# Last feed-forward stage: new chunk split and lean weight preparation; final down projection with residual preloaded into PSUM for odd row tiles

A Trainium2 kernel in Tile, reviewed for correctness before it was run.

## The reference

~~~python
import jax, jax.numpy as jnp
from jax import lax
import numpy as np
D_MODEL = 1024
BATCH = 1
SEQ = 512
DEPTH = 2
DEC_BATCH = 8
DEC_SEQ = 16
PAST_LEN = 256
CHUNK = 64
N_PREV_CHUNKS = 8
WINDOW = N_PREV_CHUNKS * CHUNK
BAND = (N_PREV_CHUNKS + 1) * CHUNK
N_HEADS = 8
HEAD_DIM = 64
ATTN_W = N_HEADS * HEAD_DIM
CONV_W = 512
CONV_K = 3
REL_CLIP = 128
N_REL = 2 * REL_CLIP + 1
D_FF = 2816
EPS = 1e-6
NEG_INF = -1e30
IN_COLS = 3 * CONV_W + 3 * ATTN_W + 2 * D_MODEL
kernel_name = "hybrid_shortconv_chunkband_macaron_step"
def _rmsnorm(x, g):
    xf = x.astype(jnp.float32)
    y = xf * lax.rsqrt(jnp.mean(xf * xf, axis=-1, keepdims=True) + EPS)
    return y.astype(x.dtype) * g
def _swiglu(h, w_gu, w_down):
    gu = h @ w_gu
    g, u = jnp.split(gu, 2, axis=-1)
    return (jax.nn.silu(g) * u) @ w_down
def _short_conv(cb, cc, cv, conv_prev, w_conv):
    u = cc * cv
    up = jnp.concatenate([conv_prev, u], axis=1)
    t = u.shape[1]
    y = w_conv[0] * up[:, 0:t]
    for j in range(1, CONV_K):
        y = y + w_conv[j] * up[:, j:j + t]
    return cb * y, up[:, -(CONV_K - 1):]
def _band_attention(q, k, v, q_pos, k_pos, rel_bias):
    s = jnp.einsum('bqhd,bkhd->bhqk', q, k).astype(jnp.float32) * (HEAD_DIM ** -0.5)
    dist = q_pos[:, None] - k_pos[None, :]
    idx = jnp.clip(dist, -REL_CLIP, REL_CLIP) + REL_CLIP
    s = s + rel_bias[:, idx].astype(jnp.float32)[None]
    qc = jnp.floor_divide(q_pos, CHUNK)[:, None]
    kc = jnp.floor_divide(k_pos, CHUNK)[None, :]
    valid = (k_pos[None, :] >= 0) & (kc <= qc) & (kc >= qc - N_PREV_CHUNKS)
    s = jnp.where(valid[None, None], s, NEG_INF)
    p = jax.nn.softmax(s, axis=-1).astype(v.dtype)
    return jnp.einsum('bhqk,bkhd->bqhd', p, v)
def _prompt_attention(q, k, v, rel_bias):
    b, s, h, d = q.shape
    nc = s // CHUNK
    pad = N_PREV_CHUNKS * CHUNK
    kp = jnp.pad(k, ((0, 0), (pad, 0), (0, 0), (0, 0)))
    vp = jnp.pad(v, ((0, 0), (pad, 0), (0, 0), (0, 0)))
    def one_chunk(c):
        qs = c * CHUNK
        qb = lax.dynamic_slice_in_dim(q, qs, CHUNK, axis=1)
        kb = lax.dynamic_slice_in_dim(kp, qs, BAND, axis=1)
        vb = lax.dynamic_slice_in_dim(vp, qs, BAND, axis=1)
        q_pos = qs + jnp.arange(CHUNK, dtype=jnp.int32)
        k_pos = qs - pad + jnp.arange(BAND, dtype=jnp.int32)
        return _band_attention(qb, kb, vb, q_pos, k_pos, rel_bias)
    out = lax.map(one_chunk, jnp.arange(nc, dtype=jnp.int32))
    out = jnp.transpose(out, (1, 0, 2, 3, 4)).reshape(b, s, h, d)
    rows = min(WINDOW, s)
    return out, k[:, -rows:], v[:, -rows:]
def _sample_attention(q, k, v, ck, cv, rel_bias):
    t = q.shape[1]
    r = ck.shape[1]
    k_all = jnp.concatenate([ck, k], axis=1)
    v_all = jnp.concatenate([cv, v], axis=1)
    q_pos = PAST_LEN + jnp.arange(t, dtype=jnp.int32)
    k_pos = jnp.concatenate([PAST_LEN - r + jnp.arange(r, dtype=jnp.int32), q_pos])
    out = _band_attention(q, k_all, v_all, q_pos, k_pos, rel_bias)
    return out, k, v
def _mixer(h, conv_prev, attn_fn, w_in, b_gate, w_conv, w_conv_out, w_attn_out, w_o):
    b, t, _ = h.shape
    z = h @ w_in
    splits = [CONV_W, 2 * CONV_W, 3 * CONV_W, 3 * CONV_W + ATTN_W,
              3 * CONV_W + 2 * ATTN_W, 3 * CONV_W + 3 * ATTN_W]
    cb, cc, cv, q, k, v, g = jnp.split(z, splits, axis=-1)
    g = jax.nn.sigmoid(g + b_gate)
    g_conv, g_attn = jnp.split(g, 2, axis=-1)
    y_conv, conv_new = _short_conv(cb, cc, cv, conv_prev, w_conv)
    q = q.reshape(b, t, N_HEADS, HEAD_DIM)
    k = k.reshape(b, t, N_HEADS, HEAD_DIM)
    v = v.reshape(b, t, N_HEADS, HEAD_DIM)
    y_attn, k_new, v_new = attn_fn(q, k, v)
    y_attn = y_attn.reshape(b, t, ATTN_W)
    m = g_conv * (y_conv @ w_conv_out) + g_attn * (y_attn @ w_attn_out)
    return m @ w_o, conv_new, k_new, v_new
def setup_inputs(seed: int = 0) -> dict:
    key = jax.random.key(seed)
    ks = jax.random.split(key, 24)
    f32 = jnp.float32
    kv_rows = min(WINDOW, PAST_LEN)
    def nrm(k, shape, scale):
        return jax.random.normal(k, shape, f32) * scale
    def gain(k, shape):
        return 1.0 + 0.02 * jax.random.normal(k, shape, f32)
    return {
        "x_prompt": nrm(ks[0], (BATCH, SEQ, D_MODEL), 1.0),
        "x_sample": nrm(ks[1], (DEC_BATCH, DEC_SEQ, D_MODEL), 1.0),
        "cache_k": nrm(ks[2], (DEPTH, DEC_BATCH, kv_rows, N_HEADS, HEAD_DIM), 1.0),
        "cache_v": nrm(ks[3], (DEPTH, DEC_BATCH, kv_rows, N_HEADS, HEAD_DIM), 1.0),
        "state_conv": nrm(ks[4], (DEPTH, DEC_BATCH, CONV_K - 1, CONV_W), 1.0),
        "norm_ffn1": gain(ks[5], (DEPTH, D_MODEL)),
        "w_ffn1_gu": nrm(ks[6], (DEPTH, D_MODEL, 2 * D_FF), D_MODEL ** -0.5),
        "w_ffn1_down": nrm(ks[7], (DEPTH, D_FF, D_MODEL), D_FF ** -0.5),
        "norm_mix": gain(ks[8], (DEPTH, D_MODEL)),
        "w_in": nrm(ks[9], (DEPTH, D_MODEL, IN_COLS), D_MODEL ** -0.5),
        "b_gate": nrm(ks[10], (DEPTH, 2 * D_MODEL), 0.02),
        "w_conv": nrm(ks[11], (DEPTH, CONV_K, CONV_W), CONV_K ** -0.5),
        "rel_bias": nrm(ks[12], (DEPTH, N_HEADS, N_REL), 0.1),
        "w_conv_out": nrm(ks[13], (DEPTH, CONV_W, D_MODEL), CONV_W ** -0.5),
        "w_attn_out": nrm(ks[14], (DEPTH, ATTN_W, D_MODEL), ATTN_W ** -0.5),
        "w_o": nrm(ks[15], (DEPTH, D_MODEL, D_MODEL), D_MODEL ** -0.5),
        "norm_ffn2": gain(ks[16], (DEPTH, D_MODEL)),
        "w_ffn2_gu": nrm(ks[17], (DEPTH, D_MODEL, 2 * D_FF), D_MODEL ** -0.5),
        "w_ffn2_down": nrm(ks[18], (DEPTH, D_FF, D_MODEL), D_FF ** -0.5),
        "norm_final": gain(ks[19], (D_MODEL,)),
    }
def reference(x_prompt, x_sample, cache_k, cache_v, state_conv,
              norm_ffn1, w_ffn1_gu, w_ffn1_down, norm_mix, w_in, b_gate, w_conv,
              rel_bias, w_conv_out, w_attn_out, w_o, norm_ffn2, w_ffn2_gu, w_ffn2_down,
              norm_final):
    xp = x_prompt
    xs = x_sample
    conv_prev_p = jnp.zeros((xp.shape[0], CONV_K - 1, CONV_W), xp.dtype)
    kp_list, vp_list, cp_list = [], [], []
    ks_list, vs_list, cs_list = [], [], []
    for l in range(DEPTH):
        rb = rel_bias[l]
        xp = xp + 0.5 * _swiglu(_rmsnorm(xp, norm_ffn1[l]), w_ffn1_gu[l], w_ffn1_down[l])
        xs = xs + 0.5 * _swiglu(_rmsnorm(xs, norm_ffn1[l]), w_ffn1_gu[l], w_ffn1_down[l])
        mp, cnp, knp, vnp = _mixer(
            _rmsnorm(xp, norm_mix[l]), conv_prev_p,
            lambda q, k, v: _prompt_attention(q, k, v, rb),
            w_in[l], b_gate[l], w_conv[l], w_conv_out[l], w_attn_out[l], w_o[l])
        ck_l = cache_k[l]
        cv_l = cache_v[l]
        ms, cns, kns, vns = _mixer(
            _rmsnorm(xs, norm_mix[l]), state_conv[l],
            lambda q, k, v: _sample_attention(q, k, v, ck_l, cv_l, rb),
            w_in[l], b_gate[l], w_conv[l], w_conv_out[l], w_attn_out[l], w_o[l])
        xp = xp + mp
        xs = xs + ms
        xp = xp + 0.5 * _swiglu(_rmsnorm(xp, norm_ffn2[l]), w_ffn2_gu[l], w_ffn2_down[l])
        xs = xs + 0.5 * _swiglu(_rmsnorm(xs, norm_ffn2[l]), w_ffn2_gu[l], w_ffn2_down[l])
        kp_list.append(knp); vp_list.append(vnp); cp_list.append(cnp)
        ks_list.append(kns); vs_list.append(vns); cs_list.append(cns)
    y_prompt = _rmsnorm(xp, norm_final)
    y_sample = _rmsnorm(xs, norm_final)
    new_k_prompt = jnp.stack(kp_list, axis=0)
    new_v_prompt = jnp.stack(vp_list, axis=0)
    new_conv_prompt = jnp.stack(cp_list, axis=0)
    new_k_sample = jnp.stack(ks_list, axis=0)
    new_v_sample = jnp.stack(vs_list, axis=0)
    new_conv_sample = jnp.stack(cs_list, axis=0)
    return (y_prompt, y_sample, new_k_prompt, new_v_prompt, new_conv_prompt,
            new_k_sample, new_v_sample, new_conv_sample)
_drawn_inputs = setup_inputs
def setup_inputs(seed=0):
    import zlib
    import numpy as np
    out = dict(_drawn_inputs(seed))
    spreads = {}
    factors = {'norm_ffn1': 3.304,
     'b_gate': 29.241,
     'rel_bias': 20.466,
     'norm_ffn2': 5.412,
     'norm_final': 8.049}
    for name, (base, spread) in spreads.items():
        noise = np.random.default_rng([zlib.crc32(name.encode()), seed]).standard_normal(out[name].shape)
        drawn = base * np.exp(spread * noise) if base else spread * noise
        out[name] = __import__('jax').numpy.asarray(drawn.astype(out[name].dtype))
    for name, factor in factors.items():
        out[name] = (out[name] * factor).astype(out[name].dtype)
    return out
~~~

## The kernel before

This version passed the check below.

Parts that the change does not touch are left out, as marked.

~~~python
from contextlib import ExitStack
import numpy as np
import concourse.bass as bass
import concourse.tile as tile
from concourse import mybir
from concourse._compat import with_exitstack
from concourse.masks import make_identity
F32 = mybir.dt.float32
F32R = mybir.dt.float32r
AF = mybir.ActivationFunctionType
ALU = mybir.AluOpType
PSUM = bass.MemoryType.PSUM
P = 128
HP = P // 2
D = 1024
L = 2
SEQ = 512
NB = 8
TS = 16
T = SEQ + NB * TS
HT = T // 2
PAST = 256
H = 8
HD = 64
AW = H * HD
CW = 512
FF = 2816
KT = D // P
FT = FF // P
FH = FT // 2
CT = CW // P
CHUNK = 64
CLIP = 128
CH = 1024
EPS = 1e-6
NEG = -1e30
USEG = 2 + TS
NP = KT // 2
NT = T // P
FFNS = {"a0": ((4, 4, 4, 4, 4, 2), 4), "b0": ((2, 4, 4, 4, 8), 0),
        "a1": ((4, 4, 4, 4, 4, 2), 0), "b1": ((3, 4, 4, 4, 4, 3), 0)}
PARTS = slice(0, 3 * P), slice(3 * P, T)
TURNS = (
    ("r0d1", "g3e1", "g3e2", "g3e2", "g3e2"), ("g0e3", "g1e2", "g1e3", "g1e3", "g1e3"),
    ("g2e3", "g2e4", "g2e7", "g2e7", "g2e7"), ("g0e3", "g0e4", "g0e7", "g0e7", "g0e7"),
)
ROWS = (1, 2)
MARGIN = 2, 4
LEAN = {"a0": (1, 6)}
XT4, XN6, XT7, X21, X22, X11, XT5 = range(7)
UW = 2 + SEQ + NB * USEG
O_G1, O_GM, O_G2, O_GF = 0, L * KT, 2 * L * KT, 3 * L * KT
O_BG = O_GF + KT
O_WC = O_BG + L * 2 * KT
O_ST = O_WC + L * 3 * CT
NSM = O_ST + L * CT * NB * 2
def chunk_at(name, j):
    at = 0
    for n in FFNS[name][0]:
        if j < at + n:
            return at, n
        at += n
def by_seven(name, j):
    at, n = chunk_at(name, j)
    return n == 4 and at + n < FT
def ffn_order(name):
    chunks, plain = FFNS[name]
    out, held, j0 = [], [], 0
    for n in chunks:
        ms = list(range(KT)) if held else []
        step = max(2, -(-KT // n))
        for j in range(j0, j0 + n):
            out.append(("std" if j < plain else "gu", j))
            if ms and by_seven(name, held[0]):
                for _ in range((ROWS if n > 2 else (1, 1)).count(j - j0)):
                    out.append(("rows", (ms[:4], held)))
# ... lines 77 to 96 left out
def stages():
# ... lines 98 to 103 left out
    def ffn(name):
        held = 0
        for what, a in ffn_order(name):
# ... lines 107 to 119 left out
            else:
                held += sum(len(js) for _, js in a)
        plain(held)
    for l in range(L):
# ... lines 124 to 143 left out
def trunk(ctx: ExitStack, tc: tile.TileContext, xin, wst, small, pbias, samplebias, kcache, vcache,
          yout, ko, vo, co):
    nc = tc.nc
    PE, DVE, ACT, POOL, SP = nc.tensor, nc.vector, nc.scalar, nc.gpsimd, nc.sync
    cp = ctx.enter_context(tc.tile_pool(name="cp", bufs=1))
    xp = ctx.enter_context(tc.tile_pool(name="xp", bufs=1))
    hp = ctx.enter_context(tc.tile_pool(name="hp", bufs=KT))
    wp = ctx.enter_context(tc.tile_pool(name="wp", bufs=3))
    tp = ctx.enter_context(tc.tile_pool(name="tp", bufs=4))
    sp = ctx.enter_context(tc.tile_pool(name="sp", bufs=2))
    ps = ExitStack()
    banks = {}
    def layout(name, pairs):
        ps.close()
        banks.clear()
        for tag, n in (("acc", 2 * pairs), ("pr", 4 - 4 * pairs), ("att", 4)):
            if n:
                banks[tag] = ps.enter_context(
                    tc.tile_pool(name=f"{tag}{name}", bufs=n, space=PSUM, reuse_waits="tile"))
    ORDERED = {mybir.EngineType.PE, mybir.EngineType.DVE, mybir.EngineType.Activation}
    def acc(name):
        return banks["acc"].tile([P, 2, 512], F32, tag="acc", name=name)
    def att(name):
        return banks["att"].tile([P, 512], F32, tag="att", name=name)
    def pr(name):
        return banks["pr"].tile([P, 512], F32, tag="pr", name=name)
    def tmp(name):
        return tp.tile([P, UW], F32, tag="t", name=name)[:, :T]
# ... lines 172 to 192 left out
    for name, (_, units) in zip([f"{k}{l}" for l in range(L) for k in "amb"], stages()):
        ns = []
        for z in units:
            if z == "gu":
                ns.append(at)
            at += 2 if z in ("gu", "mix") else 1
        if name in LEAN:
            lean.update(ns[slice(*LEAN[name])])
    def lend(n):
        z = lent[n] = pool[0].tile([P, 2, HT], F32, tag="cap", name=f"lent{n}", bufs=6).rearrange(
# ... lines 203 to 205 left out
    def load(i):
        while len(raws) <= i:
            n = len(raws)
            if n in inner and n % 4 == 3:
                raw = pool[0].tile([P, CH], F32, tag="raw", name=f"raw{n}", bufs=1)
            else:
                raw = wp.tile([P, CH], F32, tag="raw", name=f"raw{n}", bufs=3)
# ... lines 213 to 220 left out
    def source(i):
        if i >= len(slabs):
            return None
        if i not in sources:
# ... lines 225 to 230 left out
            else:
                rb = load(n + 1)
                if arg == 1 and kind == "gu":
                    if n + 2 in lean:
                        lend(n + 2)
                    st = sums[n] = pool[0].tile([P, CH], F32, tag="s65", name=f"s65_{n}", bufs=1)
# ... lines 237 to 239 left out
                elif arg == 1:
                    flush()
                    st = sums[n] = spool[0].tile([P, CH // 2], F32, tag="s6", name=f"s6_{n}", bufs=1)
# ... lines 243 to 246 left out
                elif arg == 2:
                    if kind == "gu" and n not in lean:
                        add(ra[:, h1], ra[:, h1], rb[:, h1])
                    add(ra[:, h2], sums.pop(n)[:, h1], ra[:, h2])
# ... lines 251 to 255 left out
    def prep(i):
        if i < len(ready) or i >= len(slabs):
            return
        assert i == len(ready)
        parts = source(i)
        hi = wp.tile([P, CH], F32R, tag="whi", name=f"whi{i}", bufs=3)
        lo = wp.tile([P, CH], F32R, tag="wlo", name=f"wlo{i}", bufs=3)
# ... lines 263 to 274 left out
    def slab(hold=False):
        flush()
        i = used[0]
        used[0] += 1
        while len(ready) < min(i + 2, len(slabs)):
            prep(len(ready))
            flush()
        prep(i + 2)
        if not hold:
            flush()
        return ready[i], slabs[i]
    def ahead():
        source(len(ready))
    def begin():
        prep(used[0] + 2)
# ... lines 290 to 295 left out
    class Tiles:
        def __init__(self):
            self.cur = None
            self.at = self.n = 0
        def take(self):
            if self.at == self.n:
                self.cur, (kind, _, width) = slab(hold[0])
# ... lines 303 to 308 left out
    def soon():
        return tc.high_priority(offset=300)
    def multiply(ps, ws, xs, first, last):
        (wh, wl), (xh, xl) = ws, xs
        for j, (w, x) in enumerate(((wh, xh), (wh, xl), (wl, xh))):
            for a in range(2):
                PE.matmul(ps[:, a, :HT], w, x[a] if isinstance(x, tuple) else x[:, a * HT : (a + 1) * HT],
                          start=first and j == 0, stop=last and j == 2)
    def steps(ps, ops, at=()):
        n = len(ops)
        for k, (xh, xl) in enumerate(ops):
            if k in at:
                at[k]()
            multiply(ps, tiles.take(), (xh, xl), k == 0, k == n - 1)
            yield
    def product(ps, ops, at=()):
        for _ in steps(ps, ops, at):
            pass
    def block(ps, s, half, ops, ks, start, stop):
        for kp in ks:
            w = [z[:, (half * NP + kp) * P : (half * NP + kp + 1) * P] for z in s]
            xh, xl = ops(kp)
            for j, (a, b) in enumerate(((w[0], xh), (w[0], xl), (w[1], xh))):
                PE.matmul(ps, a, b, start=start and kp == 0 and j == 0,
                          stop=stop and kp == NP - 1 and j == 2, skip_group_check=True)
    sm = cp.tile([P, NSM], F32, name="sm")
    for c in (slice(O_G1, O_G1 + KT), slice(O_G1 + KT, NSM)):
        ACT.dma_start(sm[:, c], small[:, c])
    ident = cp.tile([P, P], F32, name="ident")
    make_identity(nc, ident)
    ones = cp.tile([P, 1], F32, name="ones")
    POOL.memset(ones, 1.0)
    fold = cp.tile([P, HP], F32, name="fold")
    POOL.tensor_tensor(out=fold, in0=ident[:, :HP], in1=ident[:, HP:], op=ALU.add)
    epst = cp.tile([P, 1], F32, name="epst")
    POOL.memset(epst, EPS)
    early = cp.tile([P, 1], F32, name="early")
    less, less1 = (cp.tile([P, n * KT], F32, name=f"less{n}") for n in (L, 1))
    for z, o in ((less, O_GM), (less1, O_G1)):
        POOL.tensor_scalar(out=z, in0=sm[:, o : o + z.shape[1]], scalar1=-1.0, scalar2=None, op0=ALU.mult)
    x = [xp.tile([P, T], F32, name=f"x{k}") for k in range(KT)]
    for k in range(KT):
        SP.dma_start(x[k], xin[:, k, :])
        if k == 0:
            raws.append(wp.tile([P, CH], F32, tag="raw", name="raw0", bufs=3))
# ... lines 354 to 356 left out
    def norm(name, goff, ssum, keep):
        out = []
        for k in range(KT):
            g = sm[:, goff + k : goff + k + 1]
            hi = hp.tile([P, T], F32R, tag="hhi", name=f"hhi{name}_{k}")
            lo = hp.tile([P, T], F32R, tag="hlo", name=f"hlo{name}_{k}")
            ACT.activation(hi, x[k], AF.Copy, scale=g)
            DVE.scalar_tensor_tensor(out=lo, in0=x[k], scalar=g, in1=hi.bitcast(F32),
                                     op0=ALU.mult, op1=ALU.subtract)
            out.append((hi, lo))
        for k in range(KT):
            if k == 0:
                ACT.activation(ssum, x[k], AF.Square)
            else:
                sq = tmp(f"sq{name}_{k}")
                ACT.activation(sq, x[k], AF.Square)
                DVE.tensor_tensor(out=ssum, in0=ssum, in1=sq, op=ALU.add)
        st = Stats(name, False)
        st.caps, st.rr = (keep.tile([P, T], F32, name=f"{n}{name}") for n in ("caps", "rr"))
# ... lines 376 to 382 left out
    class Stats:
        def __init__(self, name, halved=True):
            self.name, self.halved = name, halved
            self.s = sp.tile([P, NT], F32, tag="nrms", name=f"nrms{name}", bufs=3)
            self.r = sp.tile([P, NT], F32, tag="ninv", name=f"ninv{name}", bufs=2)
# ... lines 388 to 391 left out
        def column(self, out, parts, c, start=True, stop=True):
            for i, z in enumerate(parts):
                for o in range(0, P, 32):
                    t = c * P + o
                    if self.halved:
                        t = o // HP * z.shape[1] // 2 + c * HP + o % HP
                    PE.matmul(out[o : o + 32], z[:, t : t + 32], ones[:, 0:1],
                              start=start and i == 0, stop=stop and i == len(parts) - 1)
        def roots(self):
            ACT.activation(self.s, self.ps[:, :NT], AF.Sqrt, bias=epst[:, 0:1], scale=1.0 / D)
            DVE.reciprocal(self.r, self.s)
        def turn(self, out, r):
# ... lines 404 to 408 left out
        def rows(ps, turned):
            for i in range(2):
                q = slice(i * HP, (i + 1) * HP)
                PE.matmul(ps[i], ones[q].to_broadcast([HP, P]), turned[q, : ps[i].shape[1]], start=True, stop=True)
        def spread(self, ps, turned, out):
            self.rows(ps, turned)
# ... lines 415 to 420 left out
    class Expand(Stats):
        def __init__(self, fp, name, goff):
            super().__init__(name)
            self.fp, self.goff = fp, goff
            self.ssum = fp.tile([P, T], F32, tag="ssum", name=f"ssum{name}", bufs=1)
            self.rho = fp.tile([P, T], F32, tag="rho", name=f"rho{name}", bufs=1)
            self.ops, self.late = [], []
            self.sq = self.rest = None
            self.known = False
        def final(self, m, square=True):
            kp, odd = divmod(m, 2)
            n = f"{self.name}_{kp}"
            if not odd:
                self.E = self.fp.tile([P, 3, HT], F32, name=f"xe{n}", tag="even", bufs=1)
                hi = self.fp.tile([P, 7, HT], F32R, name=f"xhi{n}", tag=f"xhi{kp}")
                lo = self.fp.tile([P, 7, HT], F32R, name=f"xlo{n}", tag=f"xlo{kp}")
                self.ops.append((hi, lo))
            else:
                O = self.fp.tile([P, 5, HT], F32, name=f"xo{n}", tag="odd", bufs=1)
            E = self.E
# ... lines 441 to 445 left out
            B = O[:, 3:5] if odd else E[:, 0:3:2]
# ... lines 447 to 473 left out
        def plain(self, m):
# ... lines 475 to 485 left out
            hi, lo = (self.fp.tile([P, 7, HT], F32R, name=f"x{i}{n}", tag=f"x{i}{kp}") for i in ("hi", "lo"))
            self.ops.append((hi, lo))
            if kp % 2 == 0:
                self.side = [hp.tile([P, T], F32R, tag=f"h{i}", name=f"x2{i}{n}") for i in ("hi", "lo")]
# ... lines 490 to 496 left out
        def mixed(self, kp):
# ... lines 498 to 502 left out
            E = self.fp.tile([P, 3, HT], F32, name=f"xe{n}", tag="even", bufs=1)
# ... lines 504 to 512 left out
            O = self.fp.tile([P, 5, HT], F32, name=f"xo{n}", tag="odd", bufs=1)
# ... lines 514 to 552 left out
    def opening(fp, name, goff, n, pairs, tails):
# ... lines 554 to 556 left out
        whi, wlo = (wp.tile([P, CH], F32R, tag=f"w{t}", name=f"w{t}0", bufs=3) for t in ("hi", "lo"))
# ... lines 558 to 569 left out
        def out(i):
# ... lines 571 to 579 left out
            u = tmp(f"u{name}_{j}") if j > 1 else fp.tile([P, T], F32, tag="cap", name=f"u{name}_{j}", bufs=6)
# ... lines 581 to 668 left out
    def gate_up(fp, n, ex, first, tails, put, j, pair, later, at):
        pa, pb, pc = (att(f"p{i}{n}")[:, :HT] for i in "abc")
        def cap(name):
            return fp.tile([P, 2, HT], F32, tag="cap", name=f"{name}{n}", bufs=6)
# ... lines 673 to 783 left out
        def tail(weights=True):
# ... lines 785 to 787 left out
            hi = hp.tile([P, T], F32R, tag="hhi", name=f"ahi{n}")
            lo = hp.tile([P, T], F32R, tag="hlo", name=f"alo{n}")
# ... lines 790 to 799 left out
    class Pair:
# ... lines 801 to 803 left out
        def product(self, n, u, g, hi, lo, held=None):
            if self.E is None:
                z = self.E = self.fp.tile([P, 3, HT], F32, name=f"de{n}", tag="even", bufs=1)
# ... lines 807 to 809 left out
            else:
                z = self.O = self.fp.tile([P, 5, HT], F32, name=f"do{n}", tag="odd", bufs=1)
# ... lines 812 to 824 left out
        def even(self, u):
            n = self.name
            self.u0 = u
            self.A, self.B = (self.fp.tile([P, 2, HT], F32, tag="cap", name=f"{i}{n}", bufs=6) for i in ("pa", "pb"))
            hi, lo = (hp.tile([P, T], F32R, tag=f"h{i}", name=f"e{i}{n}") for i in ("hi", "lo"))
# ... lines 830 to 834 left out
        def odd(self, u):
            A, B = self.A, self.B
            hi, lo = (hp.tile([P, T], F32R, tag=f"h{i}", name=f"o{i}{self.name}") for i in ("hi", "lo"))
# ... lines 838 to 843 left out
        def mixed(self):
            hi, lo = (hp.tile([P, T], F32R, tag=f"h{i}", name=f"t{i}{self.name}") for i in ("hi", "lo"))
# ... lines 846 to 848 left out
            hi, lo = (self.fp.tile([P, HT], F32R, tag=f"t4{i}{self.i}", name=f"t4{i}{self.name}", bufs=1)
# ... lines 850 to 859 left out
        def rest(self):
            E, O = self.E, self.O
# ... lines 862 to 866 left out
            hi, lo = (hp.tile([P, T], F32R, tag=f"h{i}", name=f"t{i}{self.name}") for i in ("hi", "lo"))
# ... lines 868 to 872 left out
            hi, lo = (self.fp.tile([P, HT], F32R, tag=f"t4{i}{self.i}", name=f"t4{i}{self.name}", bufs=1)
# ... lines 874 to 884 left out
    def down_rows(fp, n, ms, pairs, tails, later):
        A, B = (acc(f"d{i}{n}") for i in "ab")
# ... lines 887 to 905 left out
        def stage(name, ps, scale=0.5):
            z = fp.tile([P, 2, HT], F32, tag="cap", name=f"{name}{n}", bufs=6)
# ... lines 908 to 913 left out
        def send(z, r, cols):
            for u in range(2):
                POOL.dma_start(x[ms[2 * u + r]][:, cols], z[:, u], accum_op=ALU.add)
        def take(ps, r, cols, scale=0.5):
            for u in range(2):
                xs = x[ms[2 * u + r]][:, cols]
# ... lines 920 to 1034 left out
    def mixer(l, after):
        with tc.tile_pool(name=f"yp{l}", bufs=1, reuse_waits="tile") as yp, \
             tc.tile_pool(name=f"op{l}", bufs=1, reuse_waits="tile") as op:
            yas = yp.tile([P, CT, T], F32, name=f"ya{l}")
            h, st, stats = norm(f"m{l}", O_GM + l * KT, yas[:, 0, :], yp)
            rr = st.rr
            ycp = [yp.tile([P, 2, T], F32, name=f"yc{l}_{c}") for c in range(CT // 2)]
# ... lines 1042 to 1045 left out
            cs = st.caps[:, t1], st.caps[:, t2], op.tile([P, HT], F32, name=f"c5{l}")
            gates = {}
            def sigmoid(g, m, scale=1.0):
                bg = O_BG + l * 2 * KT + m
                ACT.activation(g, g, AF.Sigmoid, bias=sm[:, bg : bg + 1], scale=scale)
            layout(f"a{l}", 0)
            with tc.tile_pool(name=f"mp{l}", bufs=2, reuse_waits="tile") as mp:
                cn = mp.tile([P, CT, 2 * (1 + NB)], F32, name=f"cn{l}", bufs=1)
                rr2 = mp.tile([P, T], F32, name=f"rr2{l}", bufs=1)
                def pair(n, *given):
                    return seven(f"{l}_{n}", pr, ops.X, *cs, *given)
                def upper(u):
                    return lambda pb: add(u[:, t1], pb, cs[0]), lambda pc: add(u[:, t2], pc, cs[1])
                def lower(g, scale=-1.0):
                    def by(c, src):
                        DVE.scalar_tensor_tensor(out=g[:, c], in0=src, scalar=scale, in1=rr[:, c],
# ... lines 1062 to 1065 left out
                    return second, lambda pa: by(t1, pa)
                def both(n, u, g, third, last, scale=-1.0):
                    (up1, up2), (lo2, lo1) = upper(u), lower(g, scale)
                    def end1(pc):
# ... lines 1070 to 1097 left out
            with tc.tile_pool(name=f"gp{l}", bufs=1, reuse_waits="tile") as gp, \
# ... lines 1099 to 1113 left out
    class Operands:
        def __init__(self, l, pool, h, first, second):
            self.l, self.h = l, h
            self.ts = [tuple(pool.tile([P, 3, HT], F32R, name=f"t{i}{l}_{kp}") for i in ("hi", "lo"))
# ... lines 1118 to 1130 left out
        def parts(self, hi, lo, z):
            ACT.copy(hi, z)
            DVE.tensor_tensor(out=lo, in0=z, in1=hi.bitcast(F32), op=ALU.subtract)
        def early(self, kp):
            a, b = self.a[kp], self.b[kp]
            ge, _, no = self.gains(kp)
            ACT.activation(b[:, 1], x[2 * kp][:, HT:], AF.Copy, scale=ge)
            self.minus(a[:, 1], x[2 * kp][:, :HT], ge, b[:, 1])
            self.minus(a[:, 0], x[2 * kp + 1][:, HT:], no, a[:, 1])
# ... lines 1140 to 1148 left out
    def outputs(l, gp, X, st, cs, ycs, yas, sigmoid, gates):
        rr, t1, t2 = st.rr, slice(0, HT), slice(HT, T)
        spare = [gp.tile([P, 2, T], F32, name=f"mm{l}_{i}") for i in range(2)]
# ... lines 1152 to 1155 left out
        def gate_pair(m, then=None):
            n = f"{l}_{m}"
            pa, pb, pc = (att(f"q{i}{n}")[:, :HT] for i in "abc")
            u, g = gates[m], gates[m + 1] = tmp(f"g{n}"), tmp(f"g{n}_1")
            s0 = quiet()
# ... lines 1161 to 1176 left out
            flush()
            ahead()
            if then:
                then()
# ... lines 1181 to 1192 left out
        def parts(pool, tag, name, src):
            hi, lo = (pool.tile([P, T], F32R, tag=f"{tag}{i}", name=f"{name}{i}") for i in ("hi", "lo"))
            split(hi, lo, src)
            return hi, lo
        def out(m, y, then=None):
            py = acc(f"py{l}_{m}")
            product(py, y)
            if then:
                then()
# ... lines 1202 to 1208 left out
        yc, ya, mo = [], [], []
        def take(y, name, srcs):
            for c, src in enumerate(srcs):
                y.append(parts(gp, f"y{c}", f"{name}{l}_{c}", src))
        def give(ms):
            for m in ms:
                mo.append(parts(hp, "h", f"m{l}_{m}", mm[m]))
        gate_pair(2, lambda: take(yc, "yc", ycs))
        for m in range(4):
            out(m, yc)
        for m in range(4, 2 * KT, 2):
            gate_pair(m, (lambda: take(ya, "ya", [yas[:, c, :] for c in range(CT)])) if m == KT else None)
            y = yc if m < KT else ya
            last = m == 2 * KT - 2
# ... lines 1223 to 1226 left out
    def attention(l, h, norms, stats, ops, mp, yas, ycp, both, others):
# ... lines 1228 to 1230 left out
        NQ = SEQ // P
        KS = PAST + TS
        bd = mp.tile([P, NB, npair, 2 * TS], F32, name=f"bd{l}", bufs=1)
        POOL.memset(bd, 0.0)
        ks = mp.tile([P, npair, NB * TS], F32, name=f"ks{l}", bufs=1)
        qa, ka = {}, {}
        def qk(p):
            q = qa[p] = mp.tile([P, T], F32, name=f"q{l}_{p}", tag="q")
            k = ka[p] = mp.tile([P, T], F32, name=f"k{l}_{p}", tag="k")
# ... lines 1240 to 1257 left out
        norms.bank = pr(f"nps{l}")
        pv = [att(f"pv{l}_{i}") for i in range(nt - 1)] + [pr(f"pv{l}_{nt - 1}")]
        for c in range(KT // 2):
            wh, wl = chunk()
            for kk in range(2):
# ... lines 1263 to 1265 left out
                for t in range(nt):
                    for j, (w, xx) in enumerate(((wh, xh), (wh, xl), (wl, xh))):
                        PE.matmul(pv[t], xx[:, t * P : (t + 1) * P],
                                  w[:, kk * AW : (kk + 1) * AW],
                                  start=c == 0 and kk == 0 and j == 0,
                                  stop=c == KT // 2 - 1 and kk == 1 and j == 2)
        vs = [mp.tile([P, AW], F32, name=f"v{l}_{t}", bufs=1) for t in range(nt)]
        for t in (nt - 1, *range(nt - 1)):
            ACT.activation(vs[t], pv[t], AF.Copy, scale=rc[:, t : t + 1])
            POOL.dma_start(vo[l, t], vs[t])
        vnew = vs[NQ]
        for make, kp in ((ops.early, 0), (ops.early, 1), (ops.early, 2), (ops.late, 0), (ops.early, 3),
                         (ops.late, 1), (ops.late, 2), (ops.late, 3)):
            make(kp)
        for i, _ in enumerate(qk(0)):
            if i == 3:
                for kp in range(NP):
                    ops.t5(kp)
        stream = work()
        offs = [sum(P * (i + 1) for i in range(n)) for n in range(NQ)]
        weights = {}
        def scores(p):
            heads = [2 * p + e for e in range(2)]
            bias, ss, st = [], [], []
            for hh in heads:
                n = f"{l}_{hh}"
                bias.append(mp.tile([P, SEQ], F32, name=f"bias{n}", tag="bias"))
                POOL.dma_start(bias[-1], pbias[l, hh])
                POOL.memset(bias[-1][0:CHUNK, SEQ - CHUNK :], NEG)
                ss.append(mp.tile([P, offs[-1] + SEQ], F32, name=f"s{n}", tag="s") if p % 2
                          else ycp[hh % 2].rearrange("p a t -> p (a t)"))
                st.append(mp.tile([P, 2, NQ], F32, name=f"st{n}", tag="st", bufs=4))
            for rows in ((3,), (1,), (0, 2)):
                pss = [(pr if rows == (1,) else att)(f"pss{l}_{hh}_{rows[0]}") for hh in heads]
                spans, o = [], 0
                for i in rows:
                    spans.append((i, slice(o, o + (i + 1) * P)))
                    o = spans[-1][1].stop
                for i, c in spans:
                    for e in range(2):
                        r = slice(e * HD, (e + 1) * HD)
                        PE.matmul(pss[e][:, c], qa[p][r, i * P : (i + 1) * P], ka[p][r, : (i + 1) * P],
                                  start=True, stop=True)
                for i, c in spans:
                    for e in range(2):
                        w = (i + 1) * P
                        with soon():
                            DVE.tensor_tensor_reduce(
                                out=ss[e][:, offs[i] : offs[i] + w], in0=pss[e][:, c],
                                in1=bias[e][:, SEQ - w :], scale=1.0, scalar=NEG, op0=ALU.add,
                                op1=ALU.max, accum_out=st[e][:, 0, i : i + 1])
            for e, hh in enumerate(heads):
                weigh(hh, ss[e], st[e])
        def weigh(hh, s, st):
            parts = [(offs[i], (i + 1) * P) for i in range(NQ)]
            softmax(s, st, parts)
            for i, (o, w) in enumerate(parts):
                ACT.activation(s[:, o : o + w], s[:, o : o + w], AF.Copy, scale=st[:, 1, i : i + 1])
            weights[hh] = s
        order = 0, 1, 3, 2
# ... lines 1326 to 1328 left out
        def turn(p, first=None):
            if p not in turned:
                turned[p] = [mp.tile([P, offs[-1] + SEQ], F32, name=f"pt{l}_{2 * p + e}", tag="pt")
                             for e in range(2)]
            pt = turned[p]
            def blocks(ps, e, js):
                s = weights[2 * p + e]
                n = 0
                for j in js:
                    for i in range(j, NQ):
                        PE.transpose(ps[:, n : n + P], s[:, offs[i] + j * P : offs[i] + (j + 1) * P], ident)
                        n += P
            def take(copy, e, js, ps):
                n = sum(width[j] for j in js)
                with soon():
                    copy(pt[e][:, at[js[0]] : at[js[0]] + n], ps[:, :n])
            parts = ((0,), (DVE.tensor_copy,) * 2), ((1, 3), (DVE.tensor_copy, ACT.copy))
            if first is not None:
                parts = (((3, 2), (DVE.tensor_copy, ACT.copy)),) if first else (
                    parts[0], ((1,), (ACT.copy, DVE.tensor_copy)))
            for js, copies in parts:
                for e in range(2):
                    ps = (pr if first and not e else att)(f"ptp{l}_{2 * p + e}_{js[0]}")
                    blocks(ps, e, js)
                    take(copies[e], e, js, ps)
            if first is not None:
                return
            ps = pr(f"ptp{l}_{2 * p}_2")
            for e in range(2):
                blocks(ps[:, e * width[2] :], e, (2,))
            for e in range(2):
                take(DVE.tensor_copy, e, (2,), ps[:, e * width[2] :])
        def values(p):
            pt = turned.pop(p)
            py = att(f"py{l}_{p}")
            for j in range(NQ):
                for e in range(2):
                    hh = 2 * p + e
                    PE.matmul(py[e * HD : (e + 1) * HD, j * P :], vs[j][:, hh * HD : (hh + 1) * HD],
                              pt[e][:, at[j] : at[j] + width[j]], start=j == 0, stop=j == NQ - 1)
            with soon():
# ... lines 1370 to 1394 left out
        sbias = mp.tile([P, KS], F32, name=f"sbias{l}", bufs=1)
        POOL.dma_start(sbias, samplebias[l])
        G = 2
        held = {}
        def sscores(b):
            n = f"{l}_{b}"
            kcs = []
            for e, tag in enumerate("qk"):
                kc = mp.tile([P, T], F32, name=f"kc{n}_{e}", tag=tag)
                kcs.append(kc[:, : npair // 2 * KS].rearrange("p (a k) -> p a k", k=KS))
                SP.dma_start(kcs[e][:, :, :PAST], kcache[l, b, :, e * npair // 2 : (e + 1) * npair // 2])
            vraw = mp.tile([P, offs[-1] + SEQ], F32, name=f"vc{n}", tag="s")
# ... lines 1407 to 1409 left out
            vn = mp.tile([P, SEQ], F32, name=f"vn{n}", tag="bias")[:, :AW]
            POOL.memset(vn, 0.0)
            SP.dma_start(vn[:TS], vnew[rows])
            for e, kc in enumerate(kcs):
                POOL.tensor_copy(kc[:, :, PAST:], ks[:, e * npair // 2 : (e + 1) * npair // 2, rows])
            pss = att(f"spss{n}")[:, :KS]
            for p in range(npair):
                PE.matmul(pss[32 * p : 32 * p + 32], bd[:, b, p, :], kcs[2 * p // npair][:, p % (npair // 2), :],
                          start=True, stop=True)
            box = mp.tile([P, offs[-1] + SEQ], F32, name=f"ss{n}", tag="pt")
            s = box[:, :KS]
            POOL.memset(box[:, KS + 2 * P : KS + 3 * P], 0.0)
            st = mp.tile([P, 2, NQ], F32, name=f"sst{n}", tag="st", bufs=4)
            with soon():
                DVE.tensor_tensor_reduce(out=s, in0=pss, in1=sbias, scale=1.0, scalar=NEG,
                                         op0=ALU.add, op1=ALU.max, accum_out=st[:, 0, 0:1])
                softmax(s, st, [(0, KS)])
            held[b] = box, st, vraw, vn
        def weights_of(n, box):
            s = box[:, :KS]
            pt = box[:, KS : KS + 2 * P].rearrange("p (a b) -> p a b", a=2)
            pn = box[:, KS + 2 * P : KS + 3 * P]
            ptp = att(f"sptp{n}")
            for j in range(2):
                PE.transpose(ptp[:, j * P : (j + 1) * P], s[:, j * P : (j + 1) * P], ident)
            PE.transpose(ptp[:TS, 2 * P : 3 * P], s[:, PAST:], ident)
            with soon():
                ACT.copy(pt, ptp[:, : 2 * P].rearrange("p (a b) -> p a b", a=2))
                DVE.tensor_copy(pn[:TS], ptp[:TS, 2 * P : 3 * P])
        def svalues(n, box, st, vraw, vn):
            pt = box[:, KS : KS + 2 * P].rearrange("p (a b) -> p a b", a=2)
            pn = box[:, KS + 2 * P : KS + 3 * P]
            yx = mp.tile([P, P], F32, name=f"yx{n}", tag="yx")
            pys = att(f"spy{n}")[:, :P]
            for j, (w, v) in enumerate(((pn, vn), (pt[:, 0], vraw[:, 0]), (pt[:, 1], vraw[:, 1]))):
                for p in range(npair):
                    r = slice(32 * p, 32 * p + 32)
                    PE.matmul(pys[r], w[:, r], v[:, p * P : (p + 1) * P], start=j == 0, stop=j == 2)
            with soon():
                ACT.activation(yx, pys, AF.Copy, scale=st[:, 1, 0:1])
            return yx
        def give(group, yxs):
            ptx = att(f"ptx{l}_{group[0]}")
            for i, yx in enumerate(yxs):
                PE.transpose(ptx[:, i * P : (i + 1) * P], yx, ident)
            c0, c1 = SEQ + group[0] * TS, SEQ + (group[-1] + 1) * TS
            for e in range(2):
# ... lines 1457 to 1478 left out
    def softmax(s, st, parts):
        n = len(parts)
        with soon():
            DVE.tensor_scalar(out=st[:, 0, :n], in0=st[:, 0, :n], scalar1=-1.0, scalar2=None, op0=ALU.mult)
# ... lines 1483 to 1487 left out
    def conv(l, c, pair, upper, c5, rr2, cn, y):
# ... lines 1489 to 1491 left out
        u = tp.tile([P, UW], F32, name=f"u{n}", tag="t")
# ... lines 1493 to 1506 left out
                        lambda pa: minus(u[:, 2 : 2 + HT], pa, ct[:, t1]))
        POOL.tensor_copy(cn[:, c, 0:2], u[:, SEQ : SEQ + 2])
        POOL.tensor_copy(cn[:, c, 2:].rearrange("p (b t) -> p b t", b=NB), us[:, :, TS:])
        wc = [sm[:, O_WC + (l * 3 + j) * CT + c :][:, 0:1] for j in range(3)]
        ACT.activation(y[:, :SEQ], u[:, 0:SEQ], AF.Copy, scale=wc[0])
        ACT.activation(samp(y), us[:, :, 0:TS], AF.Copy, scale=wc[0])
        for j in (1, 2):
            DVE.scalar_tensor_tensor(out=y[:, :SEQ], in0=u[:, j : j + SEQ], scalar=wc[j],
                                     in1=y[:, :SEQ], op0=ALU.mult, op1=ALU.add)
            DVE.scalar_tensor_tensor(out=samp(y), in0=us[:, :, j : j + TS], scalar=wc[j],
                                     in1=samp(y), op0=ALU.mult, op1=ALU.add)
    class Final:
        def __init__(self):
            self.st = Stats("f")
            self.ssum = [pool[0].tile([P, c.stop - c.start], F32, tag=t, name=f"fsum{a}", bufs=1)
                         for a, (c, t) in enumerate(zip(PARTS, ("ssum", "rho")))]
        def all(self, ops):
            ws = [[tiles.take() for _ in ops] for m in range(KT)]
            flush()
            rr = pool[0].tile([P, T], F32, tag="cap", name="frr", bufs=6)[:, PARTS[0]]
            A, B = PARTS
            for m in range(KT):
                self.product(0, m, ops, ws[m])
                self.take(0, m, m < KT - 1)
            ends = self.ssum[0], self.sq
            for m in range(KT):
                self.product(1, m, ops, ws[m])
                if m == 1:
                    self.ps = att("npsf0")[:, : A.stop // P]
                    for b in range(A.stop // P):
                        self.st.column(self.ps[:, b : b + 1], ends, b)
                    self.root(0)
                if m == 4:
                    self.st.spread([att(f"nbcf0_{i}")[:, : A.stop // 2] for i in range(2)], self.ssum[0], rr)
                if m == 5:
                    self.ps = acc("npsf1")[:, :, 0]
                    self.add(self.ssum[1], True)
                if m > 4:
                    self.add(self.sq)
                self.take(1, m, m < 4)
                if m == 2:
                    self.turn(0)
                for k in {5: (0,), 6: (1, 2)}.get(m, ()):
                    self.out(k, A, rr)
            self.add(self.sq, False, True)
            self.root(1)
            for k in range(3, 6):
                self.out(k, A, rr)
            self.turn(1)
            for k in range(6, KT):
                self.out(k, A, rr)
            ps = acc("nbcf1")[:, :, : (B.stop - B.start) // 2]
            self.st.rows([ps[:, i] for i in range(2)], self.ssum[1])
            for k in range(KT):
                self.out(k, B, ps)
        def product(self, a, m, ops, ws):
            n = PARTS[a].stop - PARTS[a].start
            self.pd = att(f"pdf{a}_{m}")[:, :n]
            for k, ((xh, xl), (wh, wl)) in enumerate(zip(ops, ws)):
                for j, (w, z) in enumerate(((wh, xh), (wh, xl), (wl, xh))):
                    PE.matmul(self.pd, w, z[:, PARTS[a]], start=k == 0 and j == 0,
                              stop=k == len(ops) - 1 and j == 2)
        def take(self, a, m, added):
            xm = x[m][:, PARTS[a]]
            DVE.scalar_tensor_tensor(out=xm, in0=self.pd, scalar=0.5, in1=xm, op0=ALU.mult, op1=ALU.add)
            self.sq = self.ssum[a] if m == 0 else tmp(f"sqf{a}_{m}")[:, : xm.shape[1]]
            ACT.activation(self.sq, xm, AF.Square)
            if m and added:
                add(self.ssum[a], self.ssum[a], self.sq)
        def add(self, z, start=False, stop=False):
            for b in range(2):
                self.st.column(self.ps[:, b : b + 1], [z], b, start, stop)
        def root(self, a):
            cs = slice(PARTS[a].start // P, PARTS[a].stop // P)
            ACT.activation(self.st.s[:, cs], self.ps, AF.Sqrt,
                           bias=epst[:, 0:1], scale=1.0 / D)
        def turn(self, a):
            cs = slice(PARTS[a].start // P, PARTS[a].stop // P)
            DVE.reciprocal(self.st.r[:, cs], self.st.s[:, cs])
            self.st.turn(self.ssum[a], self.st.r[:, cs])
        def out(self, k, c, rr):
            z = x[k][:, c]
            y = z if c == PARTS[0] else halves(z)
            DVE.scalar_tensor_tensor(out=y, in0=y, scalar=sm[:, O_GF + k : O_GF + k + 1],
                                     in1=rr, op0=ALU.mult, op1=ALU.mult)
            (ACT if c == PARTS[1] and k % 2 else SP).dma_start(yout[:, k, c], x[k][:, c])
    fp = ExitStack()
    def open_pool(name):
        pool[0] = fp.enter_context(tc.tile_pool(name=name, bufs=1, reuse_waits="tile"))
# ... lines 1596 to 1616 left out
def _stream(i):
    def chunks(tiles):
        if not tiles:
            return np.zeros((0, P, CH), np.float32)
        t = np.concatenate([z.reshape(-1, P, P) for z in tiles])
        t = np.concatenate([t, np.zeros((-len(t) % 8, P, P), t.dtype)])
        return t.reshape(-1, 8, P, P).transpose(0, 2, 1, 3).reshape(-1, P, CH)
    out = []
# ... lines 1625 to 1686 left out
_OUTS = {
# ... lines 1688 to 1692 left out
def kernel(**inputs):
# ... lines 1694 to 1697 left out
    for name, a in _layout(inputs).items():
        a = np.ascontiguousarray(a)
        arrays[f"in_{name}"] = a
        args.append(nc.dram_tensor(f"in_{name}", a.shape, mybir.dt.from_np(a.dtype), kind="ExternalInput").ap())
    for name, shape in _OUTS.items():
        args.append(nc.dram_tensor(f"out_{name}", shape, F32, kind="ExternalOutput").ap())
# ... lines 1704 to 1723 left out
~~~

## The change

The second layer's last feed-forward stage takes the chunk split `(4, 4, 4, 4, 4, 2)`. Five of its chunks then use the seven-product scheme, and only two row tiles remain for the closing plain product. Some of its early weight slabs use the existing lean preparation path.
In the closing stage, odd output tiles get their residual from ScalarE, which writes 2·x into the PSUM bank before the matmuls accumulate onto it. ScalarE then scales the sum by 0.5 for both the new x and its square, which takes work off VectorE. An early `Sqrt` activation brings the table load forward.

~~~diff
--- before.py
+++ after.py
@@ -37,17 +37,17 @@
 USEG = 2 + TS
 NP = KT // 2
 NT = T // P
 FFNS = {"a0": ((4, 4, 4, 4, 4, 2), 4), "b0": ((2, 4, 4, 4, 8), 0),
-        "a1": ((4, 4, 4, 4, 4, 2), 0), "b1": ((3, 4, 4, 4, 4, 3), 0)}
+        "a1": ((4, 4, 4, 4, 4, 2), 0), "b1": ((4, 4, 4, 4, 4, 2), 0)}
 PARTS = slice(0, 3 * P), slice(3 * P, T)
 TURNS = (
     ("r0d1", "g3e1", "g3e2", "g3e2", "g3e2"), ("g0e3", "g1e2", "g1e3", "g1e3", "g1e3"),
     ("g2e3", "g2e4", "g2e7", "g2e7", "g2e7"), ("g0e3", "g0e4", "g0e7", "g0e7", "g0e7"),
 )
 ROWS = (1, 2)
 MARGIN = 2, 4
-LEAN = {"a0": (1, 6)}
+LEAN = {"a0": (1, 6), "b1": (1, 5)}
 XT4, XN6, XT7, X21, X22, X11, XT5 = range(7)
 UW = 2 + SEQ + NB * USEG
 O_G1, O_GM, O_G2, O_GF = 0, L * KT, 2 * L * KT, 3 * L * KT
 O_BG = O_GF + KT
@@ -1524,11 +1524,16 @@
             ws = [[tiles.take() for _ in ops] for m in range(KT)]
             flush()
             rr = pool[0].tile([P, T], F32, tag="cap", name="frr", bufs=6)[:, PARTS[0]]
             A, B = PARTS
+            ACT.activation(early, epst, AF.Sqrt)
+            ahead = None
             for m in range(KT):
-                self.product(0, m, ops, ws[m])
-                self.take(0, m, m < KT - 1)
+                now, ahead = ahead, None
+                if m % 2 == 0:
+                    ahead = self.seed(m + 1, ops, ws[m + 1])
+                self.product(0, m, ops, ws[m], now)
+                self.take(0, m, m < KT - 1, now is not None)
             ends = self.ssum[0], self.sq
             for m in range(KT):
                 self.product(1, m, ops, ws[m])
                 if m == 1:
@@ -1558,20 +1563,30 @@
             ps = acc("nbcf1")[:, :, : (B.stop - B.start) // 2]
             self.st.rows([ps[:, i] for i in range(2)], self.ssum[1])
             for k in range(KT):
                 self.out(k, B, ps)
-        def product(self, a, m, ops, ws):
+        def seed(self, m, ops, ws):
+            n = PARTS[0].stop
+            pd = att(f"pdf0_{m}")
+            PE.matmul(pd[:, HT:n], ws[0][0], ops[0][0][:, : n - HT], start=False, stop=True, skip_group_check=True)
+            ACT.activation(pd[:, :n], x[m][:, PARTS[0]], AF.Copy, scale=2.0)
+            return pd[:, :n]
+        def product(self, a, m, ops, ws, seeded=None):
             n = PARTS[a].stop - PARTS[a].start
-            self.pd = att(f"pdf{a}_{m}")[:, :n]
+            self.pd = att(f"pdf{a}_{m}")[:, :n] if seeded is None else seeded
             for k, ((xh, xl), (wh, wl)) in enumerate(zip(ops, ws)):
                 for j, (w, z) in enumerate(((wh, xh), (wh, xl), (wl, xh))):
-                    PE.matmul(self.pd, w, z[:, PARTS[a]], start=k == 0 and j == 0,
-                              stop=k == len(ops) - 1 and j == 2)
-        def take(self, a, m, added):
+                    PE.matmul(self.pd, w, z[:, PARTS[a]], start=k == 0 and j == 0 and seeded is None,
+                              stop=k == len(ops) - 1 and j == 2, skip_group_check=seeded is not None)
+        def take(self, a, m, added, seeded=False):
             xm = x[m][:, PARTS[a]]
-            DVE.scalar_tensor_tensor(out=xm, in0=self.pd, scalar=0.5, in1=xm, op0=ALU.mult, op1=ALU.add)
             self.sq = self.ssum[a] if m == 0 else tmp(f"sqf{a}_{m}")[:, : xm.shape[1]]
-            ACT.activation(self.sq, xm, AF.Square)
+            if seeded:
+                ACT.activation(self.sq, self.pd, AF.Square, scale=0.5)
+                ACT.activation(xm, self.pd, AF.Copy, scale=0.5)
+            else:
+                DVE.scalar_tensor_tensor(out=xm, in0=self.pd, scalar=0.5, in1=xm, op0=ALU.mult, op1=ALU.add)
+                ACT.activation(self.sq, xm, AF.Square)
             if m and added:
                 add(self.ssum[a], self.ssum[a], self.sq)
         def add(self, z, start=False, stop=False):
             for b in range(2):
~~~

## The check

The check is the build for the chip, then a run in the instruction-level simulator with its race detector on. The run must end, and the outputs must be finite and agree with the reference within bounds. The ways it can end:

A. it passes
B. a data race: two accesses to the same memory (SBUF, PSUM or DRAM) that nothing orders, a PSUM bank conflict among them
C. a semaphore race: a wait that different increments can meet, or an increment or clear that is not ordered with a wait and can change what the wait sees
D. deadlock or hang: instructions wait on each other for ever, whether the build finds the cycle, the simulator stops, or the run times out
E. NaN or inf turns up in an output or on the way
F. wrong values: finite, but they differ from the reference by more than the check allows
G. a read of memory that was never written or still holds another tile's data, or an access out of bounds
H. the build refuses the kernel: no space, an operand or instruction that the hardware rules do not allow, or a check of the builder such as low-precision accumulation
I. the chip stops the program with an error

## The review, before the run

**PSUM written-bits (greatest risk).** The Trainium skill's PSUM page says ScalarE writes do not change the written-bits, and that a matmul without start adds only where the bit is set. After the ScalarE write of 2·x, all 384 columns of the bank therefore need their bits set.
- Columns 320..383: the dummy matmul `PE.matmul(pd[:, HT:n], ws[0][0], ops[0][0][:, : n - HT], start=False, ...)` sets them. Using `start=False` is necessary, because a start would clear the bits of columns 0..319.
- Columns 0..319: these rely on the bank's previous user. The visible `att` users late in the stage are `pa, pb, pc = (att(...)[:, :HT] ...)` in `gate_up`, on 128 partitions and 320 columns. The last two gate-ups make six such tiles over four banks, so every bank has been covered.
- The narrower `att` users in `all`, the `Stats` columns and the spread, come in its second pass, after the seeds. The visible part of `down_rows` uses `acc`.
- Inside the loop, every unseeded `pdf0_m` starts its group and sets all 384 columns. Later seeds inherit a full bank.

**Stale bytes under the dummy.** Four banks serve eight tiles, in the order seed1, p0, seed3, p2, seed5, p4, seed7, p6. At least one seed lands on a bank whose columns 320..383 have set bits and hold an earlier tile's numbers. The dummy then adds to stale but finite data, and `ACT.activation(pd[:, :n], ..., scale=2.0)` replaces it all. The values are harmless. The remaining question is whether the simulator counts that accumulate as a refused read. This is the least trusted place.

**Order.** The dummy is the tile's first write and waits for the slot's earlier tile. ScalarE overlaps it on 320..383, so it waits for PE. The real matmuls overlap the ScalarE write and wait for it. The old tile's readers are therefore ordered transitively before the ScalarE write, and no bank conflict is visible.

**Slots.** At most two or three `pdf` tiles are live, against `att` bufs=4. Each is released by its own `take` without needing a later tile, so there is no cycle.

**Loop logic.** m=0 seeds 1, m=1 uses it, and so on up to m=7. `now` is None for even m. For tile 7 m is not 0, so `self.sq` is a `tmp`, which `ends = self.ssum[0], self.sq` needs. The local `ahead` hides the outer function only inside `all`, which does not call it. The second pass always has `seeded=None`.

**Arithmetic.** The bank holds 2x + W·a. `Square` with scale 0.5 gives the square of x + 0.5·W·a, and `Copy` with 0.5 gives x + 0.5·W·a. Both match the old VectorE form.

**x[m] hazards.** The seed reads x one iteration earlier than `take` did. All earlier row updates, accumulate DMAs included, precede it in program order, and it follows the `flush()`.

**Chunk split.** 4·5+2 = 22 = FT. `a1` already runs this same tuple with zero plain tiles. The final stage takes 8·2 = 16 weight tiles, which is two slabs of eight, against `whi`/`wlo` bufs=3; before it was three. `n > 2` is false for the last chunk, so both row units follow its second gate-up, as in `a1`. The first chunk now goes by seven, which adds a little rounding.

**LEAN.** `slice(1, 5)` lends one `cap` tile to each of units 1 to 4. `a0` already does this for units 1 to 5, with row stages alongside. In `b1` the lending falls while the norm statistics of the new operands are being settled, and first-unit results may hold `cap` tiles longer. Six slots must suffice, and the omitted bodies do not allow an exact count. A deadlock here is the second suspicion.

**Shapes, dtypes, build.** The seed's operands are float32r, 128×128 and 128×64, in one bank. `skip_group_check` covers the unusual group. `early` and the `cap`, `ssum` and `rho` tags already exist, so no new SBUF is needed.

Chances: A 0.67, B 0.03, C 0.01, D 0.09, E 0.02, F 0.08, G 0.07, H 0.03, I 0.00.
Forecast: A.

## The result

The version read memory that it had not written, or went out of bounds.

~~~text
RuntimeError: Attempt to read data for psum tensor pdf0_5_27263 (id: 776) accessed memory that's potentially conflicting with
  - pdf0_0_27220 (line 167, id: 773)
~~~

## Why

**The fault.** `seed` opens a PSUM tile with a matmul that is meant only to set written-bits:

`PE.matmul(pd[:, HT:n], ws[0][0], ops[0][0][:, : n - HT], start=False, stop=True, skip_group_check=True)`

With `HT` = 320 and `n` = 384 it covers columns 320..383. With `start=False` a matmul overwrites where the written-bit is clear and adds where it is set. Adding reads the destination. The line is therefore a pure write only if the bank's last user left columns 320..383 unmarked.

**Which bank tile 5 gets.** The loop in `all` makes its tiles in the order `pdf0_1`, `pdf0_0`, `pdf0_3`, `pdf0_2`, `pdf0_5`, `pdf0_4`, `pdf0_7`, `pdf0_6`. The ids in the message fit this: 773 for `pdf0_0`, then two tiles, then 776 for `pdf0_5`.

The `att` pool has four banks. `pdf0_5` is the fifth tile, so it is the first that must take a bank from another `pdf0` tile. The first one done is `pdf0_0`: its last reader is the VectorE `scalar_tensor_tensor` in `take` at m = 0, while `pdf0_1` is held until `take` at m = 1. The message names exactly this pair.

**The refused read.** `pdf0_0` is unseeded. Its first matmul has `start=True` over all 384 columns, so every bit is set, 320..383 included. Nothing clears those bits. When `pdf0_5` takes the bank, the dummy finds them set, adds, and so reads bytes that still belong to `pdf0_0`. The ScalarE line `ACT.activation(pd[:, :n], x[m][:, PARTS[0]], AF.Copy, scale=2.0)` would make the bytes the new tile's own, but it comes after the dummy. It is also why the later real matmuls of tile 5 are not the suspects: they follow that write.

Seeds 1 and 3 drew no message. The likely reason is that their banks last served 320-column tiles such as those of `gate_up`, whose start cleared 320..383. The dummy then overwrote. This is inferred. `pdf0_7`, the seventh tile, would meet the same fault as tile 5.

**Repair (not run).** No repair is shown. A small one that does not depend on the bank's history is to let the dummy start a group over the full width:

`PE.matmul(pd[:, :n], ws[0][0], ops[0][0][:, :n], start=True, stop=True, skip_group_check=True)`

It clears the bits, overwrites 384 columns and marks them all, reading nothing. The ScalarE write and the seeded matmuls can stay as they are. It also frees columns 0..319 from relying on bits left by an earlier tile. This cures the dependence on stale state; it does not merely quiet the checker. The cost is 384 streamed columns in place of 64.

A cheaper form would issue the present dummy only for m = 1 and m = 3, since from the fifth tile on the bank is already marked over 384 columns. It keeps the reliance on bank history (not run).

**Unrelated lines.** The new `FFNS` split, the `LEAN` entry, the early `Sqrt` and the two scaled activations in `take` play no part in this read.

**Not settled.** The run stopped here, so it does not show whether the final outputs would agree with the reference, nor whether the rest of the change is sound.

## On a chip

Probably no harm: the chip would add the dummy product to `pdf0_0`'s old numbers in columns 320..383, the bits would stay set, and the ScalarE `Copy` would then replace all 384 columns before any real accumulation. This rests on the Trainium skill's PSUM page (a matmul without start adds where the bit is set, and ScalarE writes leave the bits alone) and on the order of the lines in `seed`; no chip run is shown.

## The review in hindsight

The review found the cause and chose another letter. It wrote that "at least one seed lands on a bank whose columns 320..383 have set bits and hold an earlier tile's numbers", called this the least trusted place, and then gave G only 0.07.

"The values are harmless" was right, but it closes the wrong-values case, not the case of a read of another tile's data. The step that went wrong is the next one: whether the accumulate counts "as a refused read" was left as an open question. It could have been answered: by the rule the review had itself quoted, a matmul without start on a set bit adds, and adding reads the destination. Nothing writes those columns of the new tile before the dummy.

The review also noted "Later seeds inherit a full bank" and counted that in favour of the change. The same fact means the dummy is needless from the fifth tile on and is a certain read of the old tile. Carrying the slot count one step further, with four banks and `pdf0_0` freed first by `take` at m = 0, gives `pdf0_5` on `pdf0_0`, the pair in the message.

## What to carry to other kernels

Where a matmul without start is the first access to a new PSUM tile, ask for each reuse of the bank which columns carry a set written-bit: on those it reads the earlier tile's bytes. The simulator refuses that read even if a later write replaces the result, so "overwritten afterwards" is no defence. Count tiles against banks past the first round, since the first tiles may meet cleared bits where later ones do not. A dummy that must set bits can start a group over the full width and so read nothing (not run here); check first that no other open accumulation shares the bank, because the start clears the bits of the whole bank on the quadrants it writes.
